# Sliding-window attention: splitting the value products by key halves for all head pairs, with the second partial sum in other PSUM banks for the last two pairs, and reordering the tail

A Trainium2 kernel in raw Bass, reviewed for correctness before it was run.

## The reference

~~~python
import math
import jax
import jax.numpy as jnp
from jax import lax
import numpy as np
D_MODEL = 1024
BATCH = 1
SEQ = 512
DEPTH = 4
N_MIXERS = 3
N_HEADS = 16
HEAD_DIM = 64
Q_DIM = N_HEADS * HEAD_DIM
N_KV_HEADS = 4
GQA_GROUP = N_HEADS // N_KV_HEADS
WINDOW = 128
BLOCK = 128
GMLP_WIDTH = D_MODEL
GMLP_CHUNK = 128
GMLP_GROUPS = 8
GMLP_GROUP_DIM = GMLP_WIDTH // GMLP_GROUPS
KV_RANK = 128
IDX_HEADS = 8
IDX_DIM = 64
TOPK_MAX = 256
REL_BUCKETS = 32
REL_MAX_DIST = 128
D_FF = 2816
CONV_WIDTH = 3
EPS = 1e-6
SWA_IN = (N_HEADS + 2 * N_KV_HEADS) * HEAD_DIM
DSA_SPLITS = (Q_DIM, Q_DIM + KV_RANK, Q_DIM + KV_RANK + IDX_HEADS * IDX_DIM, Q_DIM + KV_RANK + IDX_HEADS * IDX_DIM + IDX_DIM)
DSA_IN = DSA_SPLITS[3] + IDX_HEADS
kernel_name = 'hybrid_swa_gmlp_dsa_convffn'
def rms_norm(x, g):
    xf = x.astype(jnp.float32)
    y = xf * lax.rsqrt(jnp.mean(xf * xf, axis=-1, keepdims=True) + EPS)
    return (y * g.astype(jnp.float32)).astype(x.dtype)
def layer_norm(x, g, b):
    xf = x.astype(jnp.float32)
    mu = jnp.mean(xf, axis=-1, keepdims=True)
    var = jnp.mean(jnp.square(xf - mu), axis=-1, keepdims=True)
    y = (xf - mu) * lax.rsqrt(var + EPS) * g.astype(jnp.float32) + b.astype(jnp.float32)
    return y.astype(x.dtype)
def rel_bucket(dist):
    max_exact = REL_BUCKETS // 2
    d = jnp.maximum(dist, 0)
    df = jnp.maximum(d, 1).astype(jnp.float32)
    large = max_exact + (jnp.log(df / max_exact) / math.log(REL_MAX_DIST / max_exact) * (REL_BUCKETS - max_exact)).astype(jnp.int32)
    large = jnp.minimum(large, REL_BUCKETS - 1)
    return jnp.where(d < max_exact, d, large)
def to_blocks(t):
    b, s = t.shape[:2]
    return jnp.moveaxis(t.reshape((b, s // BLOCK, BLOCK) + t.shape[2:]), 1, 0)
def from_blocks(t):
    nb, b = t.shape[:2]
    return jnp.moveaxis(t, 0, 1).reshape((b, nb * BLOCK) + t.shape[3:])
def swa_sink_attention(x, w_in, sinks, w_out, rel_bias):
    b, s, _ = x.shape
    nb = s // BLOCK
    q, k, v = jnp.split(x @ w_in, [Q_DIM, Q_DIM + N_KV_HEADS * HEAD_DIM], axis=-1)
    q = q.reshape(b, s, N_KV_HEADS, GQA_GROUP, HEAD_DIM)
    def with_prev(t):
        t = t.reshape(b, nb, BLOCK, N_KV_HEADS, HEAD_DIM)
        prev = jnp.pad(t, ((0, 0), (1, 0), (0, 0), (0, 0), (0, 0)))[:, :-1]
        return jnp.moveaxis(jnp.concatenate([prev, t], axis=2), 1, 0)
    kw, vw = with_prev(k), with_prev(v)
    q_pos = jnp.arange(BLOCK)[:, None] + BLOCK
    k_pos = jnp.arange(2 * BLOCK)[None, :]
    dist = q_pos - k_pos
    band = (dist >= 0) & (dist < WINDOW)
    first = (jnp.arange(nb) == 0)[:, None, None]
    mask = band[None] & ~(first & (k_pos < BLOCK)[None])
    bias = rel_bias[rel_bucket(dist)].astype(jnp.float32)
    bias = bias.reshape(BLOCK, 2 * BLOCK, N_KV_HEADS, GQA_GROUP).transpose(2, 3, 0, 1)
    sink = sinks.astype(jnp.float32).reshape(N_KV_HEADS, GQA_GROUP)[..., None, None]
    scale = HEAD_DIM ** -0.5
    def block_attn(args):
        qb, kb, vb, mb = args
        sc = jnp.einsum('bqkgd,bskd->bkgqs', qb, kb).astype(jnp.float32) * scale + bias
        sc = jnp.where(mb, sc, -jnp.inf)
        m = jnp.maximum(jnp.max(sc, axis=-1, keepdims=True), sink)
        p = jnp.exp(sc - m)
        p = p / (jnp.sum(p, axis=-1, keepdims=True) + jnp.exp(sink - m))
        return jnp.einsum('bkgqs,bskd->bqkgd', p.astype(vb.dtype), vb)
    o = lax.map(block_attn, (to_blocks(q), kw, vw, mask))
    return from_blocks(o).reshape(b, s, Q_DIM) @ w_out
def chunked_gmlp(x, w_in, ln_g, ln_b, w_s, b_s, w_out):
    b, s, _ = x.shape
    nc = s // GMLP_CHUNK
    u, v = jnp.split(jax.nn.gelu(x @ w_in), 2, axis=-1)
    v = layer_norm(v, ln_g, ln_b).reshape(b, nc, GMLP_CHUNK, GMLP_GROUPS, GMLP_GROUP_DIM)
    causal = jnp.tril(jnp.ones((GMLP_CHUNK, GMLP_CHUNK), dtype=bool))
    ws = jnp.where(causal, w_s, jnp.zeros_like(w_s))
    mixed = jnp.einsum('gts,bnsgc->bntgc', ws, v) + b_s.T[:, :, None]
    return (u * mixed.reshape(b, s, GMLP_WIDTH)) @ w_out
def dsa_attention(x, w_in, kv_norm_g, kidx_norm_g, w_uk, w_uv, w_out, rel_bias):
    b, s, _ = x.shape
    top_k = min(TOPK_MAX, s // 4)
    q, c_kv, q_idx, k_idx, w_idx = jnp.split(x @ w_in, list(DSA_SPLITS), axis=-1)
    q = q.reshape(b, s, N_HEADS, HEAD_DIM)
    c_kv = rms_norm(c_kv, kv_norm_g)
    q_abs = jnp.einsum('bshd,rhd->bshr', q, w_uk)
    q_idx = q_idx.reshape(b, s, IDX_HEADS, IDX_DIM)
    k_idx = rms_norm(k_idx, kidx_norm_g)
    w_idx = w_idx * (IDX_HEADS ** -0.5 * IDX_DIM ** -0.5)
    key_pos = jnp.arange(s)
    scale = HEAD_DIM ** -0.5
    def block(args):
        n, qa, qi, wi = args
        q_pos = n * BLOCK + jnp.arange(BLOCK)
        sc = jax.nn.relu(jnp.einsum('bqhd,bsd->bqhs', qi, k_idx))
        sc = jnp.einsum('bqh,bqhs->bqs', wi, sc).astype(jnp.float32)
        sc = jnp.where(key_pos[None, :] <= q_pos[:, None], sc, -jnp.inf)
        _, idx = lax.top_k(sc, top_k)
        c_sel = jax.vmap(lambda c, i: c[i])(c_kv, idx)
        dist = q_pos[None, :, None] - idx
        bias = jnp.moveaxis(rel_bias[rel_bucket(dist)], -1, 1).astype(jnp.float32)
        logits = jnp.einsum('bqhr,bqkr->bhqk', qa, c_sel).astype(jnp.float32) * scale + bias
        logits = jnp.where((dist >= 0)[:, None], logits, -jnp.inf)
        p = jax.nn.softmax(logits, axis=-1).astype(c_sel.dtype)
        return jnp.einsum('bhqk,bqkr->bqhr', p, c_sel)
    nb = s // BLOCK
    o_lat = from_blocks(lax.map(block, (jnp.arange(nb), to_blocks(q_abs), to_blocks(q_idx), to_blocks(w_idx))))
    o = jnp.einsum('bshr,rhd->bshd', o_lat, w_uv).reshape(b, s, Q_DIM)
    return o @ w_out
def conv_ffn(x, w_up, conv_w, conv_b, w_down):
    h = x @ w_up
    ch = h.shape[-1]
    h = lax.conv_general_dilated(h, conv_w[:, None, :], window_strides=(1,), padding=((CONV_WIDTH - 1, 0),), dimension_numbers=('NWC', 'WIO', 'NWC'), feature_group_count=ch) + conv_b
    gate, val = jnp.split(h, 2, axis=-1)
    return (jax.nn.silu(gate) * val) @ w_down
def setup_inputs(seed: int = 0) -> dict:
    key = jax.random.key(seed)
    ks = list(jax.random.split(key, 128))
    def nrm(shape, scale):
        return jax.random.normal(ks.pop(), shape, jnp.float32) * scale
    def gain(n):
        return 1.0 + nrm((n,), 0.02)
    inp = {}
    inp['x'] = nrm((BATCH, SEQ, D_MODEL), 1.0)
    inp['rel_bias'] = nrm((REL_BUCKETS, N_HEADS), 0.5)
    for i in range(DEPTH):
        p = 'l%d_' % i
        inp[p + 'norm_pre_mix'] = gain(D_MODEL)
        inp[p + 'norm_post_mix'] = gain(D_MODEL)
        kind = i % N_MIXERS
        if kind == 0:
            inp[p + 'attn_w_in'] = nrm((D_MODEL, SWA_IN), D_MODEL ** -0.5)
            inp[p + 'attn_sinks'] = nrm((N_HEADS,), 0.5)
            inp[p + 'attn_w_out'] = nrm((Q_DIM, D_MODEL), Q_DIM ** -0.5)
        elif kind == 1:
            inp[p + 'gmlp_w_in'] = nrm((D_MODEL, 2 * GMLP_WIDTH), D_MODEL ** -0.5)
            inp[p + 'gmlp_ln_g'] = gain(GMLP_WIDTH)
            inp[p + 'gmlp_ln_b'] = nrm((GMLP_WIDTH,), 0.02)
            inp[p + 'gmlp_w_s'] = nrm((GMLP_GROUPS, GMLP_CHUNK, GMLP_CHUNK), GMLP_CHUNK ** -0.5)
            inp[p + 'gmlp_b_s'] = 1.0 + nrm((GMLP_GROUPS, GMLP_CHUNK), 0.02)
            inp[p + 'gmlp_w_out'] = nrm((GMLP_WIDTH, D_MODEL), GMLP_WIDTH ** -0.5)
        else:
            inp[p + 'dsa_w_in'] = nrm((D_MODEL, DSA_IN), D_MODEL ** -0.5)
            inp[p + 'dsa_kv_norm'] = gain(KV_RANK)
            inp[p + 'dsa_kidx_norm'] = gain(IDX_DIM)
            inp[p + 'dsa_w_uk'] = nrm((KV_RANK, N_HEADS, HEAD_DIM), KV_RANK ** -0.5)
            inp[p + 'dsa_w_uv'] = nrm((KV_RANK, N_HEADS, HEAD_DIM), KV_RANK ** -0.5)
            inp[p + 'dsa_w_out'] = nrm((Q_DIM, D_MODEL), Q_DIM ** -0.5)
        inp[p + 'norm_pre_ffn'] = gain(D_MODEL)
        inp[p + 'norm_post_ffn'] = gain(D_MODEL)
        inp[p + 'ffn_w_up'] = nrm((D_MODEL, 2 * D_FF), D_MODEL ** -0.5)
        inp[p + 'ffn_conv_w'] = nrm((CONV_WIDTH, 2 * D_FF), CONV_WIDTH ** -0.5)
        inp[p + 'ffn_conv_b'] = nrm((2 * D_FF,), 0.02)
        inp[p + 'ffn_w_down'] = nrm((D_FF, D_MODEL), D_FF ** -0.5)
    return inp
def reference(x, rel_bias,
              l0_norm_pre_mix, l0_norm_post_mix, l0_attn_w_in, l0_attn_sinks, l0_attn_w_out,
              l0_norm_pre_ffn, l0_norm_post_ffn, l0_ffn_w_up, l0_ffn_conv_w, l0_ffn_conv_b, l0_ffn_w_down,
              l1_norm_pre_mix, l1_norm_post_mix, l1_gmlp_w_in, l1_gmlp_ln_g, l1_gmlp_ln_b, l1_gmlp_w_s, l1_gmlp_b_s, l1_gmlp_w_out,
              l1_norm_pre_ffn, l1_norm_post_ffn, l1_ffn_w_up, l1_ffn_conv_w, l1_ffn_conv_b, l1_ffn_w_down,
              l2_norm_pre_mix, l2_norm_post_mix, l2_dsa_w_in, l2_dsa_kv_norm, l2_dsa_kidx_norm, l2_dsa_w_uk, l2_dsa_w_uv, l2_dsa_w_out,
              l2_norm_pre_ffn, l2_norm_post_ffn, l2_ffn_w_up, l2_ffn_conv_w, l2_ffn_conv_b, l2_ffn_w_down,
              l3_norm_pre_mix, l3_norm_post_mix, l3_attn_w_in, l3_attn_sinks, l3_attn_w_out,
              l3_norm_pre_ffn, l3_norm_post_ffn, l3_ffn_w_up, l3_ffn_conv_w, l3_ffn_conv_b, l3_ffn_w_down):
    mixers = [
        (l0_attn_w_in, l0_attn_sinks, l0_attn_w_out),
        (l1_gmlp_w_in, l1_gmlp_ln_g, l1_gmlp_ln_b, l1_gmlp_w_s, l1_gmlp_b_s, l1_gmlp_w_out),
        (l2_dsa_w_in, l2_dsa_kv_norm, l2_dsa_kidx_norm, l2_dsa_w_uk, l2_dsa_w_uv, l2_dsa_w_out),
        (l3_attn_w_in, l3_attn_sinks, l3_attn_w_out),
    ]
    norms = [
        (l0_norm_pre_mix, l0_norm_post_mix, l0_norm_pre_ffn, l0_norm_post_ffn),
        (l1_norm_pre_mix, l1_norm_post_mix, l1_norm_pre_ffn, l1_norm_post_ffn),
        (l2_norm_pre_mix, l2_norm_post_mix, l2_norm_pre_ffn, l2_norm_post_ffn),
        (l3_norm_pre_mix, l3_norm_post_mix, l3_norm_pre_ffn, l3_norm_post_ffn),
    ]
    ffns = [
        (l0_ffn_w_up, l0_ffn_conv_w, l0_ffn_conv_b, l0_ffn_w_down),
        (l1_ffn_w_up, l1_ffn_conv_w, l1_ffn_conv_b, l1_ffn_w_down),
        (l2_ffn_w_up, l2_ffn_conv_w, l2_ffn_conv_b, l2_ffn_w_down),
        (l3_ffn_w_up, l3_ffn_conv_w, l3_ffn_conv_b, l3_ffn_w_down),
    ]
    for i in range(DEPTH):
        pre_mix, post_mix, pre_ffn, post_ffn = norms[i]
        h = rms_norm(x, pre_mix)
        kind = i % N_MIXERS
        if kind == 0:
            m = swa_sink_attention(h, *mixers[i], rel_bias)
        elif kind == 1:
            m = chunked_gmlp(h, *mixers[i])
        else:
            m = dsa_attention(h, *mixers[i], rel_bias)
        x = x + rms_norm(m, post_mix)
        x = x + rms_norm(conv_ffn(rms_norm(x, pre_ffn), *ffns[i]), post_ffn)
    return x
_drawn_inputs = setup_inputs
def setup_inputs(seed=0):
    import zlib
    import numpy as np
    out = dict(_drawn_inputs(seed))
    spreads = {}
    factors = {'l0_attn_sinks': 2.736,
     'l1_gmlp_ln_g': 3.302,
     'l1_gmlp_ln_b': 3.334,
     'l1_gmlp_b_s': 2.727,
     'l1_norm_post_ffn': 2.734,
     'l2_norm_post_mix': 5.353,
     'l2_dsa_kv_norm': 5.234,
     'l2_norm_pre_ffn': 5.07,
     'l2_norm_post_ffn': 7.042,
     'l2_ffn_conv_b': 4.846,
     'l3_norm_pre_mix': 6.759,
     'l3_norm_post_mix': 31.069,
     'l3_attn_sinks': 50.724,
     'l3_norm_pre_ffn': 22.154,
     'l3_norm_post_ffn': 42.908,
     'l3_ffn_conv_b': 21.685}
    for name, (base, spread) in spreads.items():
        noise = np.random.default_rng([zlib.crc32(name.encode()), seed]).standard_normal(out[name].shape)
        drawn = base * np.exp(spread * noise) if base else spread * noise
        out[name] = jnp.asarray(drawn.astype(out[name].dtype))
    for name, factor in factors.items():
        out[name] = (out[name] * factor).astype(out[name].dtype)
    return out
~~~

## The kernel before

This version passed the check below.

Parts that the change does not touch are left out, as marked.

~~~python
import math
from contextlib import ExitStack
import numpy as np
import concourse.bass as bass
from concourse import mybir
P = 128
D = 1024
SEQ = 512
DEPTH = 4
KT = D // P
TT = SEQ // P
HEADS = 16
HD = 64
KV_HEADS = 4
PAIRS = HEADS // 2
FF = 2816
FFT = FF // P
GROUPS = 8
IDX_HEADS = 8
IDX_IN = P + HD + IDX_HEADS
TOPK = 128
BUCKETS = 32
MAX_DIST = 128
EPS = 1e-6
RING = 4
RAW = 4
AHEAD = RING
KINDS = [i % 3 for i in range(DEPTH)]
IN_SLABS = {0: 12, 1: 16, 2: 16}
OUT_SLABS = D // P
UP_SLABS = 2 * FFT
LAYER_SLABS = [IN_SLABS[k] + OUT_SLABS + UP_SLABS + FFT for k in KINDS]
BASE = [sum(LAYER_SLABS[:i]) for i in range(DEPTH)]
SLABS = sum(LAYER_SLABS)
UNITS = PAIRS * TT
DOUBLES = UNITS // 2
ATT = {0: 0, 2: 1, 3: 2}
MASKED = -1.0e30
FUTURE = -1.0e38
TAKEN = -3.0e38
REV = 384
# ... lines 42 to 55 left out
def build(nc, slabs, x_in, gains, conv, sinks, rel_bias, onehot, wsT, ln_g, ln_b, b_s, kv_g, kidx_g, out):
    f32, f32r, bf16 = mybir.dt.float32, mybir.dt.float32r, mybir.dt.bfloat16
    ALU = mybir.AluOpType
    ACT = mybir.ActivationFunctionType
    AX = mybir.AxisListType
    bias_dram = [nc.dram_tensor(f"bias_dram{t}", [P, HEADS, 2 * P], f32, kind="Internal").ap() for t in range(2)]
    bias_rows = nc.dram_tensor("bias_rows", [HEADS, 2 * REV], f32, kind="Internal").ap()
    with ExitStack() as ctx:
        def sb(name, shape, dt=f32):
            return ctx.enter_context(nc.sbuf_tensor(name, shape, dt))
        def sem(name):
            return ctx.enter_context(nc.semaphore(name))
# ... lines 68 to 105 left out
        ps = ctx.enter_context(nc.psum_tensor("ps", [P, 8, SEQ], f32))
# ... lines 107 to 206 left out
        K_AT, Q_AT, QI_AT, SC_AT, KI_AT = 8, 16, 0, 4, 7
        WS = act[:, 8:10, :].rearrange("p a (g t) -> p (a g) t", t=P)
        LNG = act[:, 10:12, :]
        LNB = act[:, 12:14, :]
        BS = act[:, 14:16, :].rearrange("p a (g t) -> p (a g) t", t=P)
        U_AT = 16
        EXTRA = 3
        AFTER_POOL = {}
# ... lines 215 to 217 left out
        EARLY = 4
        SQUARES = TT + 2 * TT * (2 * DEPTH - 1) + TT - 1
        EARLY_TILES = {}
# ... lines 221 to 251 left out
        def two(ap):
            return ap.rearrange("p (a b) -> p a b", a=2)
        def toks(t):
            return slice(t * P, (t + 1) * P)
        flat_work = work.rearrange("p a b -> p (a b)")
        AT_OUT = 6
        AT_LAG, AT_VALUES_LAG = 3, 4
        AT_SET = 10 * P
        flat_act = act.rearrange("p a b -> p (a b)")
        AT_A_HI = {2 * c + 6: c for c in range(OUT_SLABS)}
        AT_A_LO = {2 * c + 7: c for c in range(OUT_SLABS)}
        AT_FILL = {DOUBLES: (0, (0, 1)), DOUBLES + 1: (0, (2, 3)), DOUBLES + 2: (1, (0, 1)), DOUBLES + 3: (1, (2, 3))}
        AT_LAST_QUERY = {0: range(0, 3), 1: range(3, 6), 2: range(6, KT)}
        def at_tiles(d):
            return ((3, 0), (2, 1))[d % 2]
        def at_places(flat, start, d, i):
            first, second = ((t + 1) * P for t in at_tiles(d))
            start, w = (start, first) if i == 0 else (start + 2 * first, second)
            return flat[:, start:start + 2 * w].rearrange("p (e c) -> p e c", e=2)
        def at_scored(d, i):
            return at_places(flat_act, AT_SET * (d % 3), d, i)
        def at_probs_T(d, i):
            return at_places(flat_work, AT_SET * (d % 3), d, i)
        IDX_STEPS = (TT - 1) * IDX_HEADS // 2
        CHOOSING = slice(P, SEQ)
        IDX_FILL = {1: ((4, 2, 6),), 3: ((4, 6, 8), (5, 0, 2)), 5: ((5, 2, 4),), 8: ((5, 4, 8),)}
        mask = g_pre[:, 0:(TT - 1) * SEQ // 2].bitcast(bf16).rearrange("p (t c) -> p t c", c=SEQ)
        def idx_step(i):
            return i // (TT - 1), i % (TT - 1) + 1
        SW_Q, SW_OUT, SW_OUT_LAST, SW_PT = 4, 6, 5, 7
        SW_SPLIT = PAIRS - 2
        keep_cur = same_tile[:, :].bitcast(mybir.dt.int32)
        def window(b):
            return [t for t in (b - 1, b) if t >= 0]
        def tiles_of(d):
            return 2 * (d % 2), 2 * (d % 2) + 1
        def width(b):
            return len(window(b)) * P
        def sw_pair(d):
            start = 4 * (P + 1) * (d % 4)
            return flat_work[:, start:start + 4 * (P + 1)].rearrange("p (b e c) -> p b e c", b=2, e=2)
        def sw_scored(d, i):
            return sw_pair(d)[:, i, :, :]
        def sw_own(d):
            start = 16 * (P + 1) + SEQ * (d % 3)
            return flat_work[:, start:start + SEQ].rearrange("p (b e c) -> p b e c", b=2, e=2)
        def sw_previous(d):
            return vbuf[:, d % 3, SEQ // 2:SEQ // 2 + SEQ].rearrange("p (b e c) -> p b e c", b=2, e=2)
        def sw_scores_of(d):
            bank = 2 * (d % 2)
            return ps[:, bank:bank + 2, :]
        def sw_query_bank(m):
            return SW_Q + (m == 1)
        def sw_outputs(c):
            if c < 2:
                return a_hi[:, c, :], a_lo[:, c, :]
            return h_hi[:, c - 2, :], h_lo[:, c - 2, :]
        block = ctx.enter_context(nc.Block())
        @block.sync
        def _(sp):
            def load_x(t):
                sp.dma_start(x[:, t, :], x_in[0, toks(t), :]).then_inc(x_loaded[t], 16)
            load_x(0)
            load_x(1)
            sp.dma_start(g_pre[:, :], gains[0].partition_broadcast(P)).then_inc(gains_in, 16)
            for r in range(RAW):
                sp.dma_start(raw[:, r, :], slabs[r]).then_inc(raw_in[r], 16)
# ... lines 319 to 338 left out
            for L, kind in enumerate(KINDS):
# ... lines 340 to 345 left out
                else:
# ... lines 347 to 355 left out
                    if kind == 0:
                        sp.wait_ge(sw_added, 2 * DOUBLES * (ATT[L] // 2 + 1))
                    else:
                        sp.wait_ge(at_added, 2 * DOUBLES)
# ... lines 360 to 366 left out
            sp.wait_ge(x_new, TT * 2 * DEPTH + 1)
            sp.dma_start(out[0, toks(TT - 1), SEQ:D], x[:, TT - 1, SEQ:D]).then_inc(out_done, 16)
            sp.wait_ge(out_done, 16 * (TT + 1))
        @block.gpsimd
        def _(pool):
# ... lines 372 to 386 left out
            def swa_probs(L):
# ... lines 388 to 393 left out
                def part(d):
                    first = 1 if d % 2 == 0 else 0
                    own, previous = (places[:, first:2, :, :].rearrange("p b e c -> p (b e) c")
                                     for places in (sw_own(d), sw_previous(d)))
                    pool.wait_ge(sw_pT_ev, D0 + d + 1)
                    if d >= 3:
                        pool.wait_ge(sw_values, D0 + d - 2)
                    pool.affine_select(out=previous, in_=own, compare_op=ALU.is_gt, fill=0.0, base=0,
                                       pattern=[[0, 2 * (2 - first)], [-1, P]], channel_multiplier=1).then_inc(sw_parted, 1)
                    pool.affine_select(out=own, in_=own, compare_op=ALU.is_ge, fill=0.0, base=0,
                                       pattern=[[0, 2 * (2 - first)], [1, P]], channel_multiplier=-1).then_inc(sw_parted, 1)
                pool.wait_ge(nsink_made, 1)
                pool.wait_ge(q_ev, PAIRS * a + 1)
                def normalise(d):
                    b = tiles_of(d)[0]
                    pool.wait_ge(sw_recip, D0 + d + 1)
                    probs = sw_pair(d)[:, :, :, 0:P]
                    pool.tensor_tensor(probs, probs, rden[:, b:b + 2, :].unsqueeze(3).to_broadcast([P, 2, 2, P]), ALU.mult)\
# ... lines 412 to 459 left out
        def _(sc):
            squares = [0]
            def split_hi(c, i=0):
# ... lines 463 to 465 left out
                if made(c) > RING:
                    sc.wait_ge(w_used, 4 * i + (c - (RING + EARLY if early(c - RING) else RING) + 1))
                sc.activation(w_hi[:, c % RING, :], raw[:, c % RAW, :], ACT.Copy).then_inc(hi_made, 1)
            def split_early(c):
                n = max(b for b in EARLY_TILES if b <= c)
                sc.wait_ge(early_in[c - n], 16 * passed(n))
                sc.activation(weight(0, c), early_raw[:, c - n, :], ACT.Copy).then_inc(early_hi, 1)
            def root_table():
                sc.activation(rt[:, 15:16], eps[:, 0:1], ACT.Sqrt)
# ... lines 475 to 490 left out
            def norms(k, n):
# ... lines 492 to 512 left out
                def hi(t):
                    sc.wait_ge(xn_T, TT * k + t + 1)
                    sc.activation(h_hi[:, :, toks(t)], ps[:, 2 * t:2 * t + 2, :].rearrange(
                        "p a (k t) -> p (a k) t", t=P), ACT.Copy).then_inc(h_hi_made, 1)
                def store(t):
                    sc.wait_ge(x_new, TT * (k - 1) + t + 1)
                    sc.dma_start(out[0, toks(t), :], x[:, t, :]).then_inc(out_done, 16)
                def last_tile():
                    t = TT - 1
# ... lines 522 to 534 left out
                    sc.wait_ge(x_new, TT * k)
                    sc.dma_start(out[0, toks(t), 0:SEQ], x[:, t, 0:SEQ]).then_inc(out_done, 16)
                if not post:
                    order = (root_pre, 0), (root_pre, 1), (split_hi, n), (hi, 0), (hi, 1), (split_hi, n + 1), \
# ... lines 539 to 544 left out
                for stage, number in order:
                    stage(number)
                    if k == 0 and stage is split_hi and number == n:
                        sc.wait_ge(rows_mm, 1)
                        sc.activation(flat_act[0:HEADS, D:D + 2 * REV].rearrange("p (t c) -> p t c", t=2),
                                      ps[0:HEADS, 6:8, 0:REV], ACT.Copy).then_inc(rows_sb, 1)
                    if k == 0 and stage is hi and number == 0:
                        sc.wait_ge(rows_sb, 1)
# ... lines 553 to 557 left out
            def down(n0, tiles, ready, r0, parts=0, first=False):
                def a_part(c, i=0):
# ... lines 560 to 562 left out
                    sc.wait_ge(consts_in, 16 * EXTRA)
                    sc.activation(input_places(c, tiles)[0], act[:, 4 * i + c, :], ACT.Copy).then_inc(a_hi_made, 1)
                if first:
                    a_part(0)
# ... lines 567 to 587 left out
            def attention(L):
                n, a = BASE[L], ATT[L]
                nw = n + IN_SLABS[2]
                def evac_pT(d):
# ... lines 592 to 595 left out
                    if d >= 3:
                        sc.wait_ge(at_values, d - 2)
                    sc.activation(at_probs_T(d, 0), ps[:, 4:6, 0:w], ACT.Copy).then_inc(at_pT_ev[0], 1)
                def exps(d):
                    for i in range(2):
# ... lines 601 to 606 left out
                def a_part(c):
                    sc.wait_ge(at_o_ev, 2 * c + 2)
                    if c == 2:
                        sc.wait_ge(w_used, nw)
                    sc.activation(sw_outputs(c)[0], act[:, Q_AT + c, :], ACT.Copy).then_inc(a_hi_made, 1)
                for d in range(DOUBLES + AT_VALUES_LAG + 1):
                    if AT_LAG < d < DOUBLES + AT_LAG:
# ... lines 614 to 618 left out
                    if d == 1:
                        sc.wait_ge(w_used, nw)
                        sc.activation(act[:, Q_AT + PAIRS - 1, :], ps[:, 7, :], ACT.Copy, scale=HD ** -0.5).then_inc(q_ev, 1)
                        split_hi(n + 15 + AHEAD)
                    if d == DOUBLES - 1:
# ... lines 624 to 630 left out
            def swa_mix(L):
                n, s = BASE[L], ATT[L] // 2
                D0, nq, nw = DOUBLES * s, n + 4, n + 12
                def evac_q(m):
                    sc.wait_ge(w_used, nq + m + 1)
                    sc.activation(act[:, Q_AT + m, :], ps[:, sw_query_bank(m), :], ACT.Copy, scale=HD ** -0.5).then_inc(q_ev, 1)
                def evac_pT(d):
                    sc.wait_ge(sw_pT, D0 + d + 1)
                    if d >= 3:
                        sc.wait_ge(sw_values, D0 + d - 2)
                    sc.activation(sw_own(d), ps[:, SW_PT, :].rearrange("p (b e c) -> p b e c", b=2, e=2), ACT.Copy)\
                      .then_inc(sw_pT_ev, 1)
                def exps(d):
                    sc.wait_ge(sw_sink, D0 + d + 1)
                    for i, b in enumerate(tiles_of(d)):
                        sc.wait_ge(sw_added, 2 * (D0 + d) + i + 1)
                        for e in range(2):
                            places = sw_scored(d, i)[:, e, :]
                            last = sc.activation(places, places, ACT.Exp, bias=negm[:, b, e:e + 1], scale=-1.0,
                                                 accum_out=den[:, b, e:e + 1])
                    last.then_inc(sw_exp, 1)
                def a_part(c):
                    sc.wait_ge(sw_o_ev, PAIRS * s + c + 1)
                    if c == 2:
                        sc.wait_ge(w_used, nw)
                    sc.activation(sw_outputs(c)[0], act[:, c, :], ACT.Copy).then_inc(a_hi_made, 1)
                def evac_last(m):
                    sc.wait_ge(sw_values, D0 + 2 * m + 2)
                    sc.activation(act[:, m, :], ps[:, SW_OUT_LAST, :], ACT.Copy).then_inc(sw_last_ev, 1)
                for c in range(4):
                    split_hi(n + c + AHEAD)
                evac_q(0)
                exp_table()
                for m in range(PAIRS):
                    if m == PAIRS - 1:
                        a_part(2)
                        a_part(3)
                    for d in (2 * m, 2 * m + 1):
                        if m >= 1:
                            evac_pT(d - 2)
                        exps(d)
                        if d == 0:
                            split_hi(nq + AHEAD)
                        if d in (4, 6):
                            a_part(m - 2)
                    if m + 1 < PAIRS:
                        evac_q(m + 1)
                        split_hi(nq + m + 1 + AHEAD)
                    if 1 <= m <= SW_SPLIT:
                        evac_last(m - 1)
                a_part(4)
                a_part(5)
                evac_pT(DOUBLES - 2)
                a_part(6)
                evac_pT(DOUBLES - 1)
                a_part(7)
                for j in range(EARLY):
                    split_early(nw + OUT_SLABS + j)
                for c in range(4):
                    split_hi(nw + c + AHEAD)
                root_table()
            def gmlp_in(L):
                n = BASE[L]
                for p in range(4):
                    sc.wait_ge(w_used, n + 2 * p + 2)
                    b = 2 * (p % 2)
                    sc.activation(vbuf[:, :, 256 * p:256 * p + 256],
                                  ps[:, b:b + 2, :].rearrange("p a (t c) -> p (a t) c", c=256),
                                  ACT.Gelu_apprx_tanh).then_inc(v_ev, 1)
                    split_hi(n + 2 * p + AHEAD)
                    split_hi(n + 2 * p + 1 + AHEAD)
# ... lines 702 to 710 left out
            def dsa_in(L):
# ... lines 712 to 724 left out
                def evac_qi(m):
                    sc.wait_ge(w_used, n + 2 + m + 1)
                    sc.activation(act[:, QI_AT + m, CHOOSING], ps[:, 2 + m, CHOOSING], ACT.Copy).then_inc(qi_ev, 1)
                def relu(i):
                    w = (idx_step(i)[1] + 1) * P
# ... lines 730 to 736 left out
                for i in range(IDX_STEPS):
                    if i == 2:
                        sc.wait_ge(ix_T, 2)
                        sc.activation(a_hi[:, 0, :], ps[:, 6, :], ACT.Copy).then_inc(c_hi_made, 1)
                    if i == 4:
                        evac_qi(2)
# ... lines 743 to 747 left out
                def evac_q(m, used):
                    sc.wait_ge(w_used, used)
                    sc.activation(act[:, Q_AT + m, :], ps[:, 4 + m % 4, :], ACT.Copy, scale=HD ** -0.5).then_inc(q_ev, 1)
                    split_hi(used - 1 + AHEAD)
                evac_q(0, n + 7)
                for o in range(16):
# ... lines 754 to 757 left out
                    dst = act[:, K_AT + o, :] if o < 8 else vbuf[:, (o - 8) // 2, (o % 2) * SEQ:(o % 2 + 1) * SEQ]
                    sc.activation(dst, ps[:, o % 4, :], ACT.Copy).then_inc(kvp_ev, 1)
                    if o % 8 == 7:
                        split_hi(n + 7 + o // 8 + AHEAD)
# ... lines 762 to 824 left out
        def _(ve):
# ... lines 826 to 838 left out
            def norms(k, n):
# ... lines 840 to 845 left out
                def y(t):
# ... lines 847 to 851 left out
                    ve.scalar_tensor_tensor(two(work[:, 0, :]), ps[:, 2 * t:2 * t + 2, :], rinv[:, t:t + 1],
                                            two(g_post[:, :]), ALU.mult, ALU.mult).then_inc(post_y, 1)
                def add(t):
                    ve.wait_ge(post_y, p0 + t + 1)
                    ve.tensor_tensor(x[:, t, :], x[:, t, :], work[:, 0, :], ALU.add).then_inc(x_new, 1)
# ... lines 857 to 864 left out
                def lo(t):
                    ve.wait_ge(h_hi_made, q0 + t + 1)
                    ve.tensor_tensor(h_lo[:, :, toks(t)], ps[:, 2 * t:2 * t + 2, :].rearrange(
                        "p a (k t) -> p (a k) t", t=P), h_hi[:, :, toks(t)].bitcast(f32), ALU.subtract).then_inc(h_made, 1)
                def last_tile():
                    t = TT - 1
                    ve.wait_ge(squared, SQUARES + 1)
                    ve.tensor_scalar(ms[:, t:t + 1], ss[:, t:t + 1], 1.0 / D, EPS, ALU.mult, ALU.add).then_inc(tail_ms, 1)
                    ve.wait_ge(x_new, p0 + t)
                    for half in range(2):
# ... lines 875 to 880 left out
                    for half in range(2):
                        ve.wait_ge(tail_z, half + 1)
                        cols = slice(half * SEQ, (half + 1) * SEQ)
                        ve.scalar_tensor_tensor(x[:, t, cols], work[:, 0, cols], rinv[:, t:t + 1], x[:, t, cols],
                                                ALU.mult, ALU.add).then_inc(x_new, 1)
                if not post:
                    order = (norm, 0), (norm, 1), (split_lo, n), (lo, 0), (lo, 1), (split_lo, n + 1), (split_lo, n + 2), \
# ... lines 888 to 923 left out
            def attention(L):
# ... lines 925 to 954 left out
                def evac_pT(d):
# ... lines 956 to 959 left out
                    ve.tensor_copy(at_probs_T(d, 1), ps[:, 7, 0:2 * w].rearrange("p (e c) -> p e c", e=2))\
                      .then_inc(at_pT_ev[1], 1)
                def evac_o(d):
                    tiles = slice(0, TT, 3) if d % 2 == 0 else slice(1, 3)
                    ve.wait_ge(at_values, d + 1)
# ... lines 965 to 993 left out
            def swa_mix(L):
# ... lines 995 to 997 left out
                def scored(d):
                    first = 1 if d % 2 == 0 else 0
                    ve.wait_ge(sw_scores, D0 + d + 1)
                    both = sw_scores_of(d)[:, :, 2 * P * first:].rearrange("p e (b w c) -> p e b w c", w=2, c=P)
                    ve.copy_predicated(both[:, :, :, 0, :],
                                       keep_cur.unsqueeze(1).unsqueeze(1).to_broadcast([P, 2, 2 - first, P]),
                                       both[:, :, :, 1, :]).then_inc(sw_merged, 1)
                    if d >= 4:
                        ve.wait_ge(sw_pT, D0 + d - 3)
                    for i, b in enumerate(tiles_of(d)):
                        if i == first:
                            ve.wait_ge(sw_merged, D0 + d + 1)
                        for e in range(2):
                            h = 2 * (d // 2) + e
                            last = ve.tensor_tensor_reduce(
                                sw_scored(d, i)[:, e, 0:P], sw_scores_of(d)[:, e, 2 * P * i:2 * P * i + P],
                                bias[:, h, P:2 * P] if b == 0 else bias[:, h, 0:P],
                                scale=-1.0, scalar=nsink[:, s, h:h + 1], op0=ALU.add, op1=ALU.min,
                                accum_out=negm[:, b, e:e + 1])
                        last.then_inc(sw_added, 1)
                def recip(d):
                    b = tiles_of(d)[0]
                    ve.wait_ge(sw_exp, D0 + d + 1)
                    if d >= 2:
                        ve.wait_ge(sw_norm, D0 + d - 1)
                    ve.reciprocal(rden[:, b:b + 2, :], den[:, b:b + 2, :]).then_inc(sw_recip, 1)
                def evac_o(m):
                    ve.wait_ge(sw_values, D0 + 2 * m + 2)
                    if m < SW_SPLIT:
                        ve.wait_ge(sw_last_ev, SW_SPLIT * s + m + 1)
                        ve.tensor_tensor(act[:, m, :], act[:, m, :], ps[:, SW_OUT, :], ALU.add).then_inc(sw_o_ev, 1)
                    else:
                        ve.tensor_copy(act[:, m, :], ps[:, SW_OUT, :]).then_inc(sw_o_ev, 1)
                def a_part(c):
                    hi, lo = sw_outputs(c)
                    ve.wait_ge(a_hi_made, 30 * L + c + 1)
                    ve.tensor_tensor(lo, act[:, c, :], hi.bitcast(f32), ALU.subtract).then_inc(a_made, 1)
                for g in range(2):
                    ve.wait_ge(w_used, n + g + 1)
                    for e in range(2):
                        for half in range(2):
                            last = ve.tensor_copy(act[HD * half:HD * half + HD, K_AT + 2 * g + e, :],
                                                  ps[HD * e:HD * e + HD, g, :])
                    split_lo(n + g + AHEAD)
                ve.wait_ge(w_used, n + 4)
                ve.tensor_copy(vbuf[:, :, 0:256], ps[:, 2:4, :].rearrange("p a (t c) -> p (a t) c", c=256))\
                  .then_inc(kv_ready, 1)
                if L == 0:
# ... lines 1046 to 1051 left out
                for m in range(PAIRS):
                    scored(2 * m)
                    if m >= 2:
                        evac_o(m - 2)
                    if m == PAIRS - 1:
                        split_lo(nq + m + AHEAD)
                        a_part(2)
                        a_part(3)
                    scored(2 * m + 1)
                    recip(2 * m)
                    if m in (2, 3):
                        a_part(m - 2)
                    if m < PAIRS - 1:
                        split_lo(nq + m + AHEAD)
                    recip(2 * m + 1)
                evac_o(PAIRS - 2)
                a_part(4)
                a_part(5)
                a_part(6)
                evac_o(PAIRS - 1)
                a_part(7)
                for j in range(EARLY):
                    split_early(nw + OUT_SLABS + j)
                for c in range(4):
                    split_lo(nw + c + AHEAD)
            def gmlp_in(L):
                n = BASE[L]
                for p in range(4):
                    split_lo(n + 2 * p + AHEAD)
                    split_lo(n + 2 * p + 1 + AHEAD)
                ve.wait_ge(v_ev, 4)
                for t in range(TT):
                    for q in range(2):
                        last = ve.bn_stats(bnst[:, t, q, :], vbuf[:, t, q * SEQ:(q + 1) * SEQ])
# ... lines 1086 to 1090 left out
                ve.wait_ge(bn2, 1)
                ve.tensor_scalar(ms[:, 8:8 + TT], bnag[:, :, 1], 1.0, EPS, ALU.mult, ALU.add).then_inc(bn_ms, 1)
                ve.wait_ge(bn_rt, 1)
                ve.reciprocal(rinv[:, 8:8 + TT], rt[:, 8:8 + TT]).then_inc(bn_r, 1)
# ... lines 1095 to 1101 left out
                for t in range(TT):
                    ve.wait_ge(ln1, t + 1)
                    ve.tensor_tensor(two(vbuf[:, t, :]), two(vbuf[:, t, :]), LNG, ALU.mult).then_inc(ln2, 1)
                split_lo(n + 10 + AHEAD)
                for t in range(TT):
                    ve.wait_ge(ln2, t + 1)
                    ve.tensor_tensor(two(vbuf[:, t, :]), two(vbuf[:, t, :]), LNB, ALU.add).then_inc(ln_done, 1)
                split_lo(n + 11 + AHEAD)
                for g in range(GROUPS):
                    tmp = work[:, 0, SEQ * (g % 2):SEQ * (g % 2) + SEQ]
                    ve.wait_ge(mix_done, g + 1)
                    ve.tensor_tensor(tmp.rearrange("p (n t) -> p n t", t=P),
                                     ps[:, 4 + g % 4, :].rearrange("p (n t) -> p n t", t=P),
                                     BS[:, g:g + 1, :].to_broadcast([P, TT, P]), ALU.add).then_inc(mix_b, 1)
                    ve.wait_ge(mix_b, g + 1)
                    ve.wait_ge(u_ev, g + 1)
# ... lines 1118 to 1124 left out
            def dsa_in(L):
# ... lines 1126 to 1132 left out
                ve.tensor_scalar(ms[:, 8:12], ss[:, 8:12], 1.0 / P, EPS, ALU.mult, ALU.add)
                ve.tensor_scalar(ms[:, 12:16], ss[:, 12:16], 1.0 / HD, EPS, ALU.mult, ALU.add).then_inc(ix_ms, 1)
                ve.tensor_scalar(wi[:, :, :], pin[:, :, P + HD:P + HD + IDX_HEADS],
                                 IDX_HEADS ** -0.5 * HD ** -0.5, None, ALU.mult)
# ... lines 1137 to 1183 left out
            def ffn_up(L, n0):
                def pair(c, i=0):
                    par = c % 2
                    u0 = 4 * i + (UP_SLABS * L + 2 * c)
                    for tap, done, before, sh in ((1, tap1, tap2, 1), (0, tap0, tap1, 2)):
                        for e in range(2):
# ... lines 1190 to 1192 left out
                            ve.scalar_tensor_tensor(y, ps[:, 2 * par + e, 0:SEQ - sh], conv_sb[:, L, t, tap:tap + 1], y,
                                                    ALU.mult, ALU.add).then_inc(done, 1)
                    split_lo(n0 + 2 * c + AHEAD, i)
                    ve.wait_ge(silu_done, 2 * i + (FFT * L + c + 1))
# ... lines 1197 to 1226 left out
        def _(pe):
            def forward(c, i, bank, part=range(KT), cols=slice(0, SEQ)):
                s = c % RING
                if part[0] == 0:
# ... lines 1231 to 1405 left out
            def attention(L, k):
# ... lines 1407 to 1430 left out
                def transposes_of(d):
                    for i, b in enumerate(at_tiles(d)):
# ... lines 1433 to 1442 left out
                        last.then_inc(at_pT, 1)
                def values(d):
                    if d >= 1:
                        pe.wait_ge(at_o_ev, d)
# ... lines 1447 to 1479 left out
            def swa_mix(L, k):
# ... lines 1481 to 1483 left out
                def scores(d):
# ... lines 1485 to 1489 left out
                    if d >= 2:
                        pe.wait_ge(sw_added, 2 * (D0 + d - 1))
                    for i, b in enumerate(tiles_of(d)):
                        t0, w = window(b)[0], width(b)
# ... lines 1494 to 1499 left out
                                    sw_scores_of(d)[HD * half:HD * half + HD, e, 2 * P * i + start:2 * P * i + end],
                                    act[rows, Q_AT + m, queries_of],
                                    act[rows, K_AT + m // 2, t0 * P + start:t0 * P + end], start=True, stop=True)
                    last.then_inc(sw_scores, 1)
                def transposes_of(d):
                    pe.wait_ge(sw_norm, D0 + d + 1)
                    if d >= 1:
                        pe.wait_ge(sw_pT_ev, D0 + d)
                    for i, b in enumerate(tiles_of(d)):
                        for e in range(2):
                            last = pe.transpose(ps[:, SW_PT, (2 * i + e) * P:(2 * i + e + 1) * P],
                                                sw_scored(d, i)[:, e, 0:P], ident[:, :])
                    last.then_inc(sw_pT, 1)
                def values(m):
                    g = m // 2
                    if m >= 1:
                        pe.wait_ge(sw_o_ev, PAIRS * s + m)
                    for d in (2 * m, 2 * m + 1):
                        pe.wait_ge(sw_parted, 2 * (D0 + d + 1))
                        for i, b in enumerate(tiles_of(d)):
                            for t in window(b):
                                probs = sw_own(d) if t == b else sw_previous(d)
                                for e in range(2):
                                    last = pe.matmul(ps[HD * e:HD * e + HD, SW_OUT, toks(b)],
                                                     vbuf[:, t, HD * g:HD * g + HD], probs[:, i, e, :],
                                                     start=t == window(b)[0], stop=t == b)
                        last.then_inc(sw_values, 1)
                def values_by_halves(m):
                    g = m // 2
                    first, last = (slice(HD * half, HD * half + HD) for half in range(2))
                    if m >= 1:
                        pe.wait_ge(sw_o_ev, PAIRS * s + m)
                    for d in (2 * m, 2 * m + 1):
                        pe.wait_ge(sw_parted, 2 * (D0 + d + 1))
                        for i, b in enumerate(tiles_of(d)):
                            own, previous = sw_own(d)[:, i], sw_previous(d)[:, i]
                            for wide, narrow in ((True, False), (False, True)) if b else ((True, False),):
                                for half, (keys, bank) in enumerate(((first, SW_OUT), (last, SW_OUT_LAST))):
                                    if b == 0 or wide == (half == 0):
                                        t, probs = b, own
                                    else:
                                        t, probs = b - 1, previous
                                    queries_of = slice(0, P) if wide else (first, last)[half]
                                    for e in range(2):
                                        done = pe.matmul(
                                            ps[HD * e:HD * e + HD, bank, b * P + queries_of.start:b * P + queries_of.stop],
                                            vbuf[keys, t, HD * g:HD * g + HD], probs[keys, e, queries_of],
                                            start=wide, stop=not wide or b == 0)
                        done.then_inc(sw_values, 1)
                def block_of(c, t):
                    return out_block(nw, c, t)
                def arrived(c):
                    out_arrived(L, nw, c)
# ... lines 1553 to 1556 left out
                begin, rest = range(2), range(2, KT)
                second, last = range(2, 4), range(4, KT)
                queries(0, range(KT))
                queries(1, begin)
                for m in range(PAIRS):
                    scores(2 * m)
                    scores(2 * m + 1)
                    if m >= 1:
                        transposes_of(2 * m - 2)
                        if m == 1:
                            queries(2, second)
                        elif m + 1 < PAIRS:
                            queries(m + 1, begin)
                        else:
                            pe.wait_ge(q_ev, PAIRS * (a + 1))
                            pe.wait_ge(sw_last_ev, SW_SPLIT * (s + 1))
                            arrived(0)
                            block_of(0, 2)
                        transposes_of(2 * m - 1)
                    if m == 0:
                        queries(1, rest)
                        queries(2, begin)
                    elif m == 1:
                        queries(2, last)
                    elif m + 1 < PAIRS:
                        queries(m + 1, rest)
                    else:
                        for c in range(1, 4):
                            arrived(c)
                            block_of(c, 2)
                    if 1 <= m <= SW_SPLIT:
                        values_by_halves(m - 1)
                    elif m > SW_SPLIT:
                        values(m - 1)
                transposes_of(DOUBLES - 2)
                pe.wait_ge(sw_added, 2 * DOUBLES * (s + 1))
                block_of(0, 0)
                block_of(1, 0)
                transposes_of(DOUBLES - 1)
                block_of(2, 0)
                block_of(3, 0)
                block_of(0, 1)
                block_of(1, 1)
                values(PAIRS - 1)
                block_of(2, 1)
                block_of(3, 1)
                pe.wait_ge(sw_pT_ev, DOUBLES * (s + 1))
                pe.wait_ge(sw_o_ev, PAIRS * (s + 1))
                for c in range(4):
                    block_of(c, 3).then_inc(w_used, 1)
                out_rest(L, nw, k)
            def gmlp_in(L):
                n = BASE[L]
                def mix(g):
                    pe.wait_ge(ln_done, TT)
                    pe.wait_ge(ws_masked, 1)
                    if g >= 4:
                        pe.wait_ge(mix_b, g - 3)
                    for c in range(TT):
                        last = pe.matmul(ps[:, 4 + g % 4, toks(c)], vbuf[:, c, g * P:(g + 1) * P], WS[:, g, :],
                                         start=True, stop=True)
# ... lines 1618 to 1727 left out
BIAS_READY = [1, 2, 3]
# ... lines 1729 to 1771 left out
def kernel(**inputs):
# ... lines 1773 to 1776 left out
    args = [nc.dram_tensor(n, a.shape, mybir.dt.from_np(a.dtype), kind="ExternalInput").ap() for n, a in arrays.items()]
    out = nc.dram_tensor("out", (1, SEQ, D), mybir.dt.float32, kind="ExternalOutput").ap()
# ... lines 1779 to 1782 left out
~~~

## The change

Before this change, only the first six head pairs of the sliding-window layers ran their value matmuls as two half-key streams into two PSUM banks. The change extends that scheme to all eight pairs and drops the plain version. Bank 5 belongs to the output projection by the time pairs 6 and 7 run, so their second partial sum goes to bank 0 (a finished score bank) and bank 7 (the transpose bank). ScalarE evacuates every second partial, VectorE adds the first, and the projection blocks at the tail are reordered so that tile 1 comes before tile 0.

~~~diff
--- before.py
+++ after.py
@@ -277,10 +277,9 @@
         IDX_FILL = {1: ((4, 2, 6),), 3: ((4, 6, 8), (5, 0, 2)), 5: ((5, 2, 4),), 8: ((5, 4, 8),)}
         mask = g_pre[:, 0:(TT - 1) * SEQ // 2].bitcast(bf16).rearrange("p (t c) -> p t c", c=SEQ)
         def idx_step(i):
             return i // (TT - 1), i % (TT - 1) + 1
-        SW_Q, SW_OUT, SW_OUT_LAST, SW_PT = 4, 6, 5, 7
-        SW_SPLIT = PAIRS - 2
+        SW_Q, SW_OUT, SW_PT = 4, 6, 7
         keep_cur = same_tile[:, :].bitcast(mybir.dt.int32)
         def window(b):
             return [t for t in (b - 1, b) if t >= 0]
         def tiles_of(d):
@@ -299,8 +298,10 @@
             return vbuf[:, d % 3, SEQ // 2:SEQ // 2 + SEQ].rearrange("p (b e c) -> p b e c", b=2, e=2)
         def sw_scores_of(d):
             bank = 2 * (d % 2)
             return ps[:, bank:bank + 2, :]
+        def sw_last_bank(m):
+            return {PAIRS - 2: 0, PAIRS - 1: SW_PT}.get(m, 5)
         def sw_query_bank(m):
             return SW_Q + (m == 1)
         def sw_outputs(c):
             if c < 2:
@@ -655,9 +656,9 @@
                         sc.wait_ge(w_used, nw)
                     sc.activation(sw_outputs(c)[0], act[:, c, :], ACT.Copy).then_inc(a_hi_made, 1)
                 def evac_last(m):
                     sc.wait_ge(sw_values, D0 + 2 * m + 2)
-                    sc.activation(act[:, m, :], ps[:, SW_OUT_LAST, :], ACT.Copy).then_inc(sw_last_ev, 1)
+                    sc.activation(act[:, m, :], ps[:, sw_last_bank(m), :], ACT.Copy).then_inc(sw_last_ev, 1)
                 for c in range(4):
                     split_hi(n + c + AHEAD)
                 evac_q(0)
                 exp_table()
@@ -675,15 +676,17 @@
                             a_part(m - 2)
                     if m + 1 < PAIRS:
                         evac_q(m + 1)
                         split_hi(nq + m + 1 + AHEAD)
-                    if 1 <= m <= SW_SPLIT:
+                    if m == PAIRS - 1:
+                        a_part(4)
+                        a_part(5)
+                    if m >= 1:
                         evac_last(m - 1)
-                a_part(4)
-                a_part(5)
                 evac_pT(DOUBLES - 2)
                 a_part(6)
                 evac_pT(DOUBLES - 1)
+                evac_last(PAIRS - 1)
                 a_part(7)
                 for j in range(EARLY):
                     split_early(nw + OUT_SLABS + j)
                 for c in range(4):
@@ -1022,13 +1025,10 @@
                         ve.wait_ge(sw_norm, D0 + d - 1)
                     ve.reciprocal(rden[:, b:b + 2, :], den[:, b:b + 2, :]).then_inc(sw_recip, 1)
                 def evac_o(m):
                     ve.wait_ge(sw_values, D0 + 2 * m + 2)
-                    if m < SW_SPLIT:
-                        ve.wait_ge(sw_last_ev, SW_SPLIT * s + m + 1)
-                        ve.tensor_tensor(act[:, m, :], act[:, m, :], ps[:, SW_OUT, :], ALU.add).then_inc(sw_o_ev, 1)
-                    else:
-                        ve.tensor_copy(act[:, m, :], ps[:, SW_OUT, :]).then_inc(sw_o_ev, 1)
+                    ve.wait_ge(sw_last_ev, PAIRS * s + m + 1)
+                    ve.tensor_tensor(act[:, m, :], act[:, m, :], ps[:, SW_OUT, :], ALU.add).then_inc(sw_o_ev, 1)
                 def a_part(c):
                     hi, lo = sw_outputs(c)
                     ve.wait_ge(a_hi_made, 30 * L + c + 1)
                     ve.tensor_tensor(lo, act[:, c, :], hi.bitcast(f32), ALU.subtract).then_inc(a_made, 1)
@@ -1063,11 +1063,11 @@
                         a_part(m - 2)
                     if m < PAIRS - 1:
                         split_lo(nq + m + AHEAD)
                     recip(2 * m + 1)
-                evac_o(PAIRS - 2)
                 a_part(4)
                 a_part(5)
+                evac_o(PAIRS - 2)
                 a_part(6)
                 evac_o(PAIRS - 1)
                 a_part(7)
                 for j in range(EARLY):
@@ -1511,31 +1511,19 @@
                                                 sw_scored(d, i)[:, e, 0:P], ident[:, :])
                     last.then_inc(sw_pT, 1)
                 def values(m):
                     g = m // 2
-                    if m >= 1:
-                        pe.wait_ge(sw_o_ev, PAIRS * s + m)
-                    for d in (2 * m, 2 * m + 1):
-                        pe.wait_ge(sw_parted, 2 * (D0 + d + 1))
-                        for i, b in enumerate(tiles_of(d)):
-                            for t in window(b):
-                                probs = sw_own(d) if t == b else sw_previous(d)
-                                for e in range(2):
-                                    last = pe.matmul(ps[HD * e:HD * e + HD, SW_OUT, toks(b)],
-                                                     vbuf[:, t, HD * g:HD * g + HD], probs[:, i, e, :],
-                                                     start=t == window(b)[0], stop=t == b)
-                        last.then_inc(sw_values, 1)
-                def values_by_halves(m):
-                    g = m // 2
                     first, last = (slice(HD * half, HD * half + HD) for half in range(2))
+                    if m == PAIRS - 2:
+                        pe.wait_ge(sw_added, 2 * (D0 + DOUBLES - 1))
                     if m >= 1:
                         pe.wait_ge(sw_o_ev, PAIRS * s + m)
                     for d in (2 * m, 2 * m + 1):
                         pe.wait_ge(sw_parted, 2 * (D0 + d + 1))
                         for i, b in enumerate(tiles_of(d)):
                             own, previous = sw_own(d)[:, i], sw_previous(d)[:, i]
                             for wide, narrow in ((True, False), (False, True)) if b else ((True, False),):
-                                for half, (keys, bank) in enumerate(((first, SW_OUT), (last, SW_OUT_LAST))):
+                                for half, (keys, bank) in enumerate(((first, SW_OUT), (last, sw_last_bank(m)))):
                                     if b == 0 or wide == (half == 0):
                                         t, probs = b, own
                                     else:
                                         t, probs = b - 1, previous
@@ -1568,9 +1556,9 @@
                         elif m + 1 < PAIRS:
                             queries(m + 1, begin)
                         else:
                             pe.wait_ge(q_ev, PAIRS * (a + 1))
-                            pe.wait_ge(sw_last_ev, SW_SPLIT * (s + 1))
+                            pe.wait_ge(sw_last_ev, PAIRS * (s + 1) - 2)
                             arrived(0)
                             block_of(0, 2)
                         transposes_of(2 * m - 1)
                     if m == 0:
@@ -1583,24 +1571,23 @@
                     else:
                         for c in range(1, 4):
                             arrived(c)
                             block_of(c, 2)
-                    if 1 <= m <= SW_SPLIT:
-                        values_by_halves(m - 1)
-                    elif m > SW_SPLIT:
+                    if m >= 1:
                         values(m - 1)
                 transposes_of(DOUBLES - 2)
                 pe.wait_ge(sw_added, 2 * DOUBLES * (s + 1))
+                block_of(0, 1)
+                block_of(1, 1)
+                transposes_of(DOUBLES - 1)
+                block_of(2, 1)
+                block_of(3, 1)
+                pe.wait_ge(sw_last_ev, PAIRS * (s + 1) - 1)
                 block_of(0, 0)
                 block_of(1, 0)
-                transposes_of(DOUBLES - 1)
+                values(PAIRS - 1)
                 block_of(2, 0)
                 block_of(3, 0)
-                block_of(0, 1)
-                block_of(1, 1)
-                values(PAIRS - 1)
-                block_of(2, 1)
-                block_of(3, 1)
                 pe.wait_ge(sw_pT_ev, DOUBLES * (s + 1))
                 pe.wait_ge(sw_o_ev, PAIRS * (s + 1))
                 for c in range(4):
                     block_of(c, 3).then_inc(w_used, 1)
~~~

## The check

The check is the build for the chip, then a run in the instruction-level simulator with its race detector on. The run must end, and the outputs must be finite and agree with the reference within bounds. The ways it can end:

A. it passes
B. a data race: two accesses to the same memory (SBUF, PSUM or DRAM) that nothing orders, a PSUM bank conflict among them
C. a semaphore race: a wait that different increments can meet, or an increment or clear that is not ordered with a wait and can change what the wait sees
D. deadlock or hang: instructions wait on each other for ever, whether the build finds the cycle, the simulator stops, or the run times out
E. NaN or inf turns up in an output or on the way
F. wrong values: finite, but they differ from the reference by more than the check allows
G. a read of memory that was never written or still holds another tile's data, or an access out of bounds
H. the build refuses the kernel: no space, an operand or instruction that the hardware rules do not allow, or a check of the builder such as low-precision accumulation
I. the chip stops the program with an error

## The review, before the run

The tail was traced with `PAIRS` = 8, `DOUBLES` = 16 and D0 = 16·s. Output blocks of tile t are taken to fill banks 2t and 2t+1, as the later norm reads `ps[:, 2 * t:2 * t + 2, :]`.

**Bank 5, pairs 0 to 5.** `evac_o(m)` now always waits for `sw_last_ev` at `PAIRS * s + m + 1`. The next `values` waits for `sw_o_ev`, so bank 5 is free by then. `block_of(0, 2)` waits for `PAIRS * (s + 1) - 2` = 8s+6, which is `evac_last(5)`. Safe.

**Bank 0, pair 6.** The earlier user is `scores(14)`. `values(6)` waits for `sw_added` at 2·(D0+15), so both tiles of d = 14 have been read. d = 15 sits in banks 2 and 3. `block_of(0, 0)` later waits for `sw_last_ev` at 8s+7, which is `evac_last(6)`. Safe.

**Banks 2 and 3.** `block_of(0, 1)` follows the wait for all `sw_added`. Safe.

**Bank 7, pair 7.** This place deserves the least trust. PE runs `transposes_of(15)`, which fills all 512 columns of bank 7. It then runs four blocks and `values(7)`, whose second half-stream also goes to bank 7 (`sw_last_bank(7)` is `SW_PT`).

ScalarE must read bank 7 in `evac_pT(15)` before that write. The waits PE performs before the d = 14 matmuls of `values(7)` are these:
- `sw_pT_ev` ≥ D0+15, inside `transposes_of(15)`. This is `evac_pT(14)`.
- `sw_last_ev` ≥ 8s+7. This is `evac_last(6)`, earlier still on ScalarE.
- `sw_o_ev` ≥ 8s+7. This is `evac_o(6)`, which depends on `evac_last(6)` and on `a_part(5)`.
- `sw_parted` ≥ 2·(D0+15). This is `part(14)`, which waits only for `sw_pT_ev` ≥ D0+15.

ScalarE's order is `evac_last(6)`, `evac_pT(14)`, `a_part(6)`, `evac_pT(15)`. All four waits reach no further than `evac_pT(14)`. The matmuls of d = 14 write columns 0 to 255 of bank 7 (tiles 0 and 1) on all partitions, and `evac_pT(15)` reads the whole bank. Nothing orders the two.

The wait for `sw_parted` at 2·(D0+16) does imply `evac_pT(15)`, but it guards only the d = 15 matmuls. `pe.wait_ge(sw_pT_ev, DOUBLES * (s + 1))` would close the gap, yet it still stands after `values(PAIRS - 1)`. In the old version `values(7)` wrote only bank 6, so that position was sufficient.

In practice four projection blocks run between the transposes and `values(7)`, so the read probably finishes first and the numbers would come out right. That is timing, and a detector that follows semaphores will not accept it. The Trainium skill's page on PSUM also says a TensorE write and a ScalarE read of one bank and quadrant at the same time are a collision, with no hardware arbitration.

**Bank 7 afterwards.** `evac_last(7)` waits for `sw_values` at D0+16. `block_of(c, 3)` waits for `sw_o_ev` at 8(s+1), which implies `evac_last(7)`. Safe.

**Deadlock.**
- `evac_last(6)` precedes `evac_pT(14)` on ScalarE, and `values(6)` precedes `transposes_of(14)` on PE. `values(6)` needs only `part(13)`, hence `evac_pT(13)`.
- `a_part(4)` and `a_part(5)` need `evac_o(4)` and `evac_o(5)`, both issued inside the VectorE loop.
- `evac_o(6)` after `a_part(5)` has no cycle.

**Counts.** `sw_last_ev` gains 8 per layer and every wait now uses `PAIRS * s`. `sw_values` still gains one per d and `sw_o_ev` one per pair.

**Numerics.** The half-key split is the one already used for pairs 0 to 5. A wide `start=True` covers 128 queries, then the narrow half accumulates on a subset of those columns before the next tile starts. `act[:, 6, :]` and `act[:, 7, :]` are written by ScalarE before the VectorE add.

Chances: A 0.13, B 0.79, C 0.01, D 0.02, E 0.01, F 0.02, G 0.01, H 0.01, I 0.00.
Forecast: B.

## The result

The version failed with a data race.

~~~text
PsumBankConflict: PSUM bank conflict (core 0): PE WRITE(ps) and the earlier Activation READ(ps) both use PSUM bank 7, partitions 0-31, and nothing orders them: the earlier instruction is Activation instruction #139 and engine PE is only synchronized with Activation instructions through #137. Two engines may not access one 2048-byte PSUM bank within the same 32-partition quadrant at the same time, reads included and whether or not their bytes overlap (here partitions 0-127 on Activation and 0-63 on PE): the bank is one single-ported RAM per partition and the hardware does not arbitrate. On trn2 the NEFF runs to completion and NRT reports TRAINIUM_NC_ERROR_TYPE_PSUM_COLLISION (NRT_EXEC_COMPLETED_WITH_ERR, code 1004), a colliding read can return corrupted data and a colliding Activation or DVE write is mostly dropped; measured for every pairing of a PE write, an Activation read or write and a DVE read or write in one block, clean across quadrants and across banks. Order the two with a semaphore wait, or put them on different banks. (neuron-cc's scheduler fences such pairs, in a pass concourse does not run; Tile serializes the accesses to each PSUM bank.)
Prior Instruction I-1231 : ACT Activation wait:S[sw_values]>=13 out=[dt.float32@work_set+2064:[[4096, 128], [1, 512]]] in=[dt.float32@ps_set+3584:[[4096, 128], [1, 512]], 0, 1, 0] func=ActivationFunctionType.Copy  update:S[sw_pT_ev]++1
Current Instruction I-7569 :  PE Matmult out=[dt.float32@ps_set+3584:[[4096, 64], [1, 128]]] in=[dt.float32@work_set+265232:[[4096, 64], [1, 128]], dt.float32@vbuf_set+262336:[[4096, 64], [1, 64]]] start_tensor_calc=True stop_tensor_calc=True tile_size=(64, 64) tile_position=(64, 0) 
~~~

## The repair

A later version passed the same check. Against the failing version:

~~~diff
--- before.py
+++ after.py
@@ -1509,18 +1509,20 @@
                         for e in range(2):
                             last = pe.transpose(ps[:, SW_PT, (2 * i + e) * P:(2 * i + e + 1) * P],
                                                 sw_scored(d, i)[:, e, 0:P], ident[:, :])
                     last.then_inc(sw_pT, 1)
                 def values(m):
                     g = m // 2
                     first, last = (slice(HD * half, HD * half + HD) for half in range(2))
                     if m == PAIRS - 2:
                         pe.wait_ge(sw_added, 2 * (D0 + DOUBLES - 1))
+                    elif m == PAIRS - 1:
+                        pe.wait_ge(sw_pT_ev, D0 + DOUBLES)
                     if m >= 1:
                         pe.wait_ge(sw_o_ev, PAIRS * s + m)
                     for d in (2 * m, 2 * m + 1):
                         pe.wait_ge(sw_parted, 2 * (D0 + d + 1))
                         for i, b in enumerate(tiles_of(d)):
                             own, previous = sw_own(d)[:, i], sw_previous(d)[:, i]
                             for wide, narrow in ((True, False), (False, True)) if b else ((True, False),):
                                 for half, (keys, bank) in enumerate(((first, SW_OUT), (last, sw_last_bank(m)))):
                                     if b == 0 or wide == (half == 0):
~~~

## Why

**The fault.** The change gives pair 7's second partial sum a new home: `sw_last_bank(7)` returns `SW_PT`, which is bank 7. ScalarE reads that bank in `evac_pT(d)`. The new `values(7)` writes it without waiting for the last of those reads.

**What the message names.** The prior instruction is an Activation that waits for `S[sw_values]>=13` and updates `sw_pT_ev`. In `evac_pT` the wait is `D0 + d - 2`, made only for d ≥ 3, so 13 means D0 = 0 and d = 15. The output offset 2064 agrees: `sw_own(15)` starts at 16·129 + 512·(15 % 3) = 2064. The input offset 3584 is 7·512, and all 512 columns are read.

The current instruction is a matmul into the same offset 3584, 64 partitions by 128 columns.
- Its `vbuf` offset is 262336 = 64·4096 + 192, so keys start at partition 64, t = 0 and g = 3. That is the second key half.
- Its probabilities are at 265232 = 64·4096 + 3088, and 3088 = 2064 + 512·2. That is `sw_own(14)`, since 14 % 3 = 2.
- Start and stop are both true, which the code gives only for b = 0.

So it is the first bank 7 write of `values(7)`: d = 14, tile 0, e = 0.

**Why nothing orders them.** Before that matmul PE has waited for these, and for others (`sw_norm` and `sw_added` among them) that reach no further on ScalarE:
- `sw_pT_ev` ≥ 15, in `transposes_of(15)`. This is `evac_pT(14)`.
- `sw_last_ev` ≥ 7, which is `evac_last(6)`.
- `sw_o_ev` ≥ 7, which is `evac_o(6)`.
- `sw_parted` ≥ 30, which is `part(14)` and again rests on `evac_pT(14)`.

ScalarE's code order is `evac_pT(14)`, `a_part(6)`, `evac_pT(15)`, one activation each. Counted that way, the message's #139 and #137 fit exactly, with `a_part(6)` as #138 between them: PE knows of `evac_pT(14)` and nothing later.

`sw_parted` ≥ 32 would imply `evac_pT(15)`, but it guards only the d = 15 matmuls. The wait `pe.wait_ge(sw_pT_ev, DOUBLES * (s + 1))` stands after `values(PAIRS - 1)`. Before the change that was early enough, because pair 7 wrote only bank 6 and the next writers of bank 7 were the tile 3 blocks.

The bytes overlap too. The d = 14 matmuls write columns 0 to 255, which hold the transposed probabilities of d = 15, tile 2, for both heads.

**The repair.** The two added lines are the whole repair: `elif m == PAIRS - 1:` and `pe.wait_ge(sw_pT_ev, D0 + DOUBLES)`. At s = 0 the value is 16, which only `evac_pT(15)` can supply. The increment sits on the reading activation itself. PE therefore cannot write bank 7 before the read is complete, so the lines cure the race.

They close no cycle. `evac_pT(15)` needs `transposes_of(15)`, earlier on PE, and `sw_values` ≥ 13, from `values(6)`. `a_part(6)` before it needs only `evac_o(6)`. The repaired version passed.

The wait for `sw_added` on pair 6 guards bank 0. The later `sw_pT_ev` wait has the same value and is now redundant. Both stood in the failing version too, so neither is the cure.

**Not settled.** No run shows whether the two accesses overlapped in time, or whether the numbers would have been wrong. The code repeats the pattern in the second sliding-window layer (D0 = 16), but the one report shown is from the first layer. The time the new wait costs is not shown.

## On a chip

Yes, it can do harm. The tool message and the Trainium skill's page on PSUM say that a TensorE write and a ScalarE read in one bank and quadrant at once are not arbitrated, end in status 1004 and can corrupt the read. By the code, a write that came before the read would also replace the transposed probabilities of tile 2, but whether the timing on a chip would bring either about is not shown.

## The review in hindsight

The review was right in letter, place and pair of instructions. The deciding step was to list the waits that PE performs close before the d = 14 matmuls of `values(7)` and turn each into the last ScalarE instruction it implies: "All four waits reach no further than `evac_pT(14)`." It also saw that the d = 15 wait comes one group too late and that the standing `sw_pT_ev` wait had been sufficient only for the old bank choice.

Some small statements are weaker than they look. The list of PE's waits leaves out `sw_norm` ≥ D0+16 in `transposes_of(15)` and `sw_added` ≥ 2·(D0+16), but neither reaches past `evac_pT(14)`. Under Deadlock, `values(6)` also needs `sw_added` and `sw_o_ev`, not `part(13)` alone; no cycle follows from that. `part(14)` does not wait "only for `sw_pT_ev` ≥ D0+15": `part` also waits for `sw_values` at `D0 + d - 2`. That reaches `values(5)` and changes nothing.

The remark "so the read probably finishes first" was not worked out. `a_part(6)`, which stands before `evac_pT(15)` on ScalarE, waits for `sw_o_ev` ≥ 8s+7, the same event that `values(7)` waits for on PE. If that event came last, PE would have two bank 6 matmuls before its first write to bank 7, while ScalarE would still have two whole activations to run. The review rightly did not rest its forecast on that remark.

## What to carry to other kernels

When a change sends an old loop's output to a PSUM bank that another stage uses, list the last read and the last write of that bank by every other engine, and for each find the wait on the new writer's engine that reaches it. A wait that stands later in the code, or that guards only the second half of the writes, does not cover the first write. Turn each earlier wait into the exact instruction it implies and compare it with that access's place in its own engine's order. Work standing between the two on the writing engine is not an order.
